# A change to a kernel

A Trainium2 kernel in Tile for eight cores. Each change is traced through the code before it is run; then its result is given, and at the end why.

## The inputs

From the reference program:

~~~python
D_MODEL = 1024
BATCH = 1
SEQ = 512
DEPTH = 1
D_MIX = D_MODEL
W_CONF = D_MIX // 4
W_POOL = D_MIX // 4
W_SCONV = D_MIX // 4
W_ATTN = D_MIX - W_CONF - W_POOL - W_SCONV
CONF_WIDTH = 31
POOL_WINDOWS = (2, 4, 8, 16)
POOL_GROUP = W_POOL // len(POOL_WINDOWS)
SCONV_WIDTH = 3
ATTN_HEAD_DIM = 64
ATTN_HEADS = W_ATTN // ATTN_HEAD_DIM
ATTN_BLOCK = 128
SPLIT_SIZES = (W_CONF, W_CONF, W_POOL, W_SCONV, W_SCONV, W_SCONV, W_ATTN, W_ATTN, W_ATTN)
D_IN = sum(SPLIT_SIZES)
PEER_HEADS = 8
PEER_NKEYS = 128
PEER_EXPERTS = PEER_NKEYS * PEER_NKEYS
PEER_DKEY = 256
PEER_TOPK = 16
PEER_CHUNK = 128
DEEPNORM_ALPHA = (2 * DEPTH) ** 0.25
DEEPNORM_BETA = (8 * DEPTH) ** -0.25
LN_EPS = 1e-5
kernel_name = "hybrid_headgroup_peer_deepnorm"
_first_inputs = setup_float32
_narrow_inputs = setup_float32
~~~

The reference program's inputs, by name, type and shape, before any split over the cores:

~~~text
x: bfloat16 [1, 512, 1024]
w_in: bfloat16 [1, 1024, 2304]
conv_a_w: bfloat16 [1, 31, 256]
conv_a_b: bfloat16 [1, 256]
norm_a_g: bfloat16 [1, 256]
norm_a_b: bfloat16 [1, 256]
pool_w: bfloat16 [1, 4, 64, 64]
pool_scale: bfloat16 [1, 256]
conv_c_w: bfloat16 [1, 3, 256]
w_out: bfloat16 [1, 1024, 1024]
ln1_g: bfloat16 [1, 1024]
ln1_b: bfloat16 [1, 1024]
peer_wq: bfloat16 [1, 1024, 2048]
peer_keys: bfloat16 [1, 8, 2, 128, 128]
peer_u: bfloat16 [1, 16384, 1024]
peer_v: bfloat16 [1, 16384, 1024]
ln2_g: bfloat16 [1, 1024]
ln2_b: bfloat16 [1, 1024]
~~~

## The kernel

This version passes the check below.

~~~python
from contextlib import ExitStack
import numpy as np
import ml_dtypes
import concourse.bass as bass
from concourse import mybir
BF = mybir.dt.bfloat16
F32 = mybir.dt.float32
I32 = mybir.dt.int32
U16 = mybir.dt.uint16
ACT = mybir.ActivationFunctionType
ALU = mybir.AluOpType
AX = mybir.AxisListType
RG = [list(range(8))]
ALPHA = 2.0 ** 0.25
EPS = 1e-5
NU = 4
NC = 54
CHUNKS = [(0, 1, 16, 0), (1, 1, 8, 16), (2, 2, 5, 24), (4, 4, 3, 34), (8, 8, 1, 46)]
ALL8 = ("core_a", "core_b", "hbm")
def input_shard_spec():
    return {
        "peer_u": (None, ALL8, None),
        "peer_v": (None, ALL8, None),
        "peer_wq": (None, None, ALL8),
        "peer_keys": (None, ALL8, None, None, None),
    }
def _consts():
    bf = ml_dtypes.bfloat16
    ident = np.eye(128, dtype=np.float32)
    perm = np.zeros((128, 96), np.float32)
    for j in range(96):
        perm[64 + j if j < 32 else j - 32, j] = 1.0
    a1 = np.float32(bf(ALPHA))
    a2 = np.float32(bf(ALPHA - a1))
    wsel = np.zeros((128, 136), np.float32)
    sel8 = np.zeros((128, 128), np.float32)
    for p in range(128):
        wsel[p, 8 * (p % 16) + 7] = 1.0
        sel8[p % 8, p] = 1.0
    c1 = np.concatenate([ident, perm], axis=1).astype(bf)
    c2 = np.concatenate([a1 * ident, a2 * ident, wsel, sel8], axis=1).astype(bf)
    cp = np.zeros((8, 128, 512 + 256 + 2), np.float32)
    wins = (2, 4, 8, 16)
    for c in range(8):
        q = 64 * c + np.arange(128) % 64
        cp[c, :, :512] = np.where(np.arange(512)[None, :] < q[:, None], 0.0, -1e30)
        for g, w in enumerate(wins):
            for t in range(64):
                cnt = min(64 * c + t + 1, w)
                for s in range(cnt):
                    cp[c, 32 + t - s, 512 + g * 64 + t] += 1.0 / cnt
                cp[c, 32 + t, 512 + g * 64 + t] -= 1.0
        cp[c, :, 768] = 0.0 if c == 0 else 1.0
    comb = np.zeros((128, 128), np.float32)
    for p in range(128):
        comb[p, (p // 8) * 8:(p // 8) * 8 + 8] = 0.125
    cf = np.concatenate([np.float32(ALPHA) * ident, comb], axis=1)
    return c1, c2, cp.astype(bf), cf
def kernel(tc, ins, outs):
    nc = tc.nc
    out = outs[0]
    c1_np, c2_np, cp_np, cf_np = _consts()
    c1_d = nc.inline_tensor(c1_np, name="c_one")
    c2_d = nc.inline_tensor(c2_np, name="c_two")
    cp_d = nc.inline_tensor(cp_np, name="c_pid")
    cf_d = nc.inline_tensor(cf_np, name="c_f32")
    pid = nc.partition_id()
    x = ins["x"]
    def after(inst, dep):
        tc.add_manual_dep(inst.ins, dep.ins.name, mybir.DependencyInfo(mybir.DependencyClass.Sync, mybir.DependencyReason.DATA), reason="load order")
        return inst
    def exchange(dst, src, stream=None, **pattern):
        with tc.collective(replica_groups=RG, shared_outs=[dst], sems=1, stream=stream) as cc_:
            (recv,) = cc_.sems
            inc = cc_.remote_dma_broadcast_einops(dst, src, remote_sem=recv, **pattern)
            cc_.wait_inc(recv, inc, acquire=[dst])
            return cc_.last_trigger
    with ExitStack() as es:
        per = es.enter_context(tc.tile_pool(name="per", bufs=1))
        psA = es.enter_context(tc.tile_pool(name="psA", bufs=4, space=bass.MemoryType.PSUM))
        psF = es.enter_context(tc.tile_pool(name="psF", bufs=4, space=bass.MemoryType.PSUM))
        def pa(shape, dt, name):
            return psA.tile(shape, dt, name=name, tag="A")
        def pf(shape, dt, name):
            return psF.tile(shape, dt, name=name, tag="F")
        c1 = per.tile([128, 224], BF, name="c1")
        c2 = per.tile([128, 520], BF, name="c2")
        cp = per.tile([128, 770], BF, name="cp")
        cf = per.tile([128, 256], F32, name="cf")
        ident = c1[:, 0:128]
        perm = c1[:, 128:224]
        alph = c2[:, 0:256].rearrange("p (a t) -> p a t", a=2)
        wsel = c2[:, 256:392]
        sel8 = c2[0:8, 392:520]
        alphf = cf[:, 0:128]
        comb = cf[:, 128:256]
        wq = per.tile([128, 8, 256], BF, name="wq")
        lng = per.tile([8, 2, 128], BF, name="lng")
        mhalf = per.tile([128, 1], F32, name="mhalf")
        nc.gpsimd.memset(mhalf[:], -0.5)
        epst = per.tile([128, 1], F32, name="epst")
        nc.gpsimd.memset(epst[:], EPS)
        on1 = per.tile([128, 128], BF, name="on1")
        nc.gpsimd.memset(on1[:], 1.0 / 1024)
        fr = es.enter_context(ExitStack())
        upl = es.enter_context(tc.tile_pool(name="upl", bufs=8))
        frp = fr.enter_context(tc.tile_pool(name="frp", bufs=1))
        on2 = frp.tile([128, 128], BF, name="on2")
        nc.gpsimd.memset(on2[:], 1.0 / 256)
        win = frp.tile([128, 8, 2304], BF, name="win")
        wout = frp.tile([128, 8, 1024], BF, name="wout")
        w_in = ins["w_in"][0].rearrange("(k p) c -> p k c", p=128)
        w_o = ins["w_out"][0].rearrange("(k p) c -> p k c", p=128)
        xw = frp.tile([128, 1024], BF, name="xw")
        vec = frp.tile([62, 128], BF, name="vec")
        vec2 = frp.tile([30, 128], BF, name="vec2")
        nc.scalar.dma_start(out=vec[:], in_=ins["conv_a_w"][0].rearrange("k (b c) -> (k b) c", b=2))
        nc.sync.dma_start(out=c1[:], in_=c1_d[:, :])
        nc.sync.dma_start(out=win[:, 0:4, 1792:2304], in_=w_in[:, 0:4, 1792:2304])
        nc.sync.dma_start(out=xw[0:64, :], in_=x[0, bass.ds(pid * 64, 64), :])
        nc.sync.dma_start(out=xw[64:96, :], in_=x[0, bass.ds(((pid + 7) & 7) * 64 + 32, 32), :])
        nc.sync.dma_start(out=win[:, 4:8, 1792:2304], in_=w_in[:, 4:8, 1792:2304])
        rows = [("conv_a_b", 2), ("conv_c_w", 6), ("pool_scale", 2), ("norm_a_g", 2), ("norm_a_b", 2), ("ln1_g", 8), ("ln1_b", 8)]
        off = {}
        r0 = 0
        for nm, n in rows:
            off[nm] = r0
            src = ins[nm][0]
            if len(src.shape) == 2:
                src = src.rearrange("a b -> (a b)")
            nc.gpsimd.dma_start(out=vec2[r0:r0 + n, :], in_=src.rearrange("(r c) -> r c", c=128))
            r0 += n
        nvec = r0
        nc.sync.dma_start(out=win[:, :, 1536:1792], in_=w_in[:, :, 1536:1792])
        nc.sync.dma_start(out=cp[:], in_=cp_d[bass.ds(pid, 1), :, :].rearrange("o p f -> (o p) f"))
        nc.sync.dma_start(out=win[:, :, 0:512], in_=w_in[:, :, 0:512])
        poolw = frp.tile([128, 2, 64], BF, name="poolw")
        kn = frp.tile([128, 2, 128], BF, name="kn")
        un = [upl.tile([128, 2, 1024], BF, name="uv") for i in range(8)]
        u_src = ins["peer_u"][0].rearrange("(i j) d -> j i d", j=128)
        v_src = ins["peer_v"][0].rearrange("(i j) d -> j i d", j=128)
        flag = per.tile([128, 1], F32, name="flag")
        yT = frp.tile([128, 8, 64], BF, name="yT")
        sched = es.enter_context(ExitStack())
        sched.enter_context(tc.manual_schedule(engines={mybir.EngineType.PE}))
        warm = frp.tile([128, 1], F32, name="warm")
        nc.scalar.activation(warm[:], mhalf[:], ACT.Sigmoid)
        pvec = pa([128, 62], BF, "pvec")
        nc.tensor.transpose(pvec[:], vec[:], ident[0:62, 0:62])
        vecT = frp.tile([128, 62], F32, name="vecT")
        nc.vector.tensor_copy(vecT[:], pvec[:])
        xT = frp.tile([128, 8, 96], BF, name="xT")
        px = pa([128, 8, 96], BF, "px")
        for k in range(8):
            nc.tensor.transpose(px[:, k, :], xw[0:96, k * 128:(k + 1) * 128], perm[0:96, :])
        with tc.high_priority():
            nc.vector.tensor_copy(xT[:], px[:])
        xo = xT[:, :, 32:96]
        kv = per.tile([128, 256], BF, name="kv")
        kvg = per.tile([128, 8, 256], BF, name="kvg")
        pk = pa([128, 2, 64], F32, "pk")
        for b in range(2):
            for k in range(8):
                nc.tensor.matmul(pk[:, b, :], lhsT=win[:, k, 1792 + b * 128:1792 + (b + 1) * 128], rhs=xo[:, k, :], start=k == 0, stop=k == 7)
        pv = pa([128, 128], F32, "pv")
        for hf in range(2):
            for k in range(8):
                nc.tensor.matmul(pv[hf * 64:(hf + 1) * 64, :], lhsT=xo[:, k, :], rhs=win[:, k, 2048 + hf * 128:2048 + (hf + 1) * 128], start=k == 0, stop=k == 7)
        with tc.high_priority():
            nc.scalar.copy(kv[:, 0:128], pk[:].rearrange("p b t -> p (b t)"))
            kvc = nc.vector.tensor_copy(kv[:, 128:256], pv[:])
            trig = exchange(kvg[:], kv[:], repeat="R p f -> S p R f")
        after(nc.sync.dma_start(out=win[:, :, 512:1024], in_=w_in[:, :, 512:1024]), kvc)
        order = [nc.sync.dma_start(out=win[:, :, 1024:1536], in_=w_in[:, :, 1024:1536])]
        def load(dst, src):
            order.append(after(nc.sync.dma_start(out=dst, in_=src), order[0]))
        after(order[0], trig)
        order[0] = trig
        load(poolw[:], ins["pool_w"][0].rearrange("(b g) c e -> (g c) b e", g=2))
        load(c2[:], c2_d[:, :])
        for k4 in (3, 2, 1, 0):
            load(wout[:, k4 * 2:k4 * 2 + 2, :], w_o[:, k4 * 2:k4 * 2 + 2, :])
        load(wq[:], ins["peer_wq"][0].rearrange("(k p) c -> p k c", p=128))
        load(kn[:], ins["peer_keys"][0, 0].rearrange("p n c -> n p c"))
        for i in range(NU):
            load(un[i][:], u_src[:, 2 * i:2 * i + 2, :])
        diagc = frp.tile([128, 6, 128], BF, name="diagc")
        pvec2 = pa([128, 30], BF, "pvec2")
        nc.tensor.transpose(pvec2[:, 0:nvec], vec2[0:nvec, :], ident[0:nvec, 0:nvec])
        vecT2 = per.tile([128, 30], F32, name="vecT2")
        nc.vector.tensor_copy(vecT2[:, 0:nvec], pvec2[:, 0:nvec])
        nc.vector.tensor_copy(flag[:], cp[:, 768:769])
        diag = frp.tile([128, 62, 128], BF, name="diag")
        dord = [(k, b) for b in range(2) for k in range(31)]
        for n, (k, b) in enumerate(dord):
            r = k * 2 + b
            if n % 5 < 3:
                nc.vector.tensor_scalar(diag[:, r, :], ident, vecT[:, r:r + 1], None, ALU.mult)
            else:
                nc.scalar.mul(diag[:, r, :], ident, vecT[:, r:r + 1])
        def vcol(nm, b):
            return vecT2[:, off[nm] + b:off[nm] + b + 1]
        for r in range(6):
            nc.vector.tensor_scalar(diagc[:, r, :], ident, vcol("conv_c_w", r), None, ALU.mult)
        qT = frp.tile([128, 2, 64], BF, name="qT")
        pq = pa([128, 2, 64], F32, "pq")
        for b in range(2):
            for k in range(8):
                nc.tensor.matmul(pq[:, b, :], lhsT=win[:, k, 1536 + b * 128:1536 + (b + 1) * 128], rhs=xo[:, k, :], start=k == 0, stop=k == 7)
        nc.scalar.copy(qT[:], pq[:])
        pzs = []
        for g in range(2):
            pz = pf([128, 512], F32, "pz")
            nc.tensor.matmul(pz[:], lhsT=ident, rhs=cp[:, 0:512], start=True, stop=False)
            pzs.append(pz)
        def proj(col, name, t0=0):
            ps = pa([128, 2, 96 - t0], F32, name)
            for b in range(2):
                for k in range(8):
                    nc.tensor.matmul(ps[:, b, :], lhsT=win[:, k, col + b * 128:col + (b + 1) * 128], rhs=xT[:, k, t0:96], start=k == 0, stop=k == 7)
            return ps
        pag = proj(256, "pag")
        pav = proj(0, "pav")
        sg = frp.tile([128, 2, 96], F32, name="sg")
        nc.scalar.activation(sg[:], pag[:], ACT.Sigmoid)
        uT = frp.tile([128, 2, 96], BF, name="uTc")
        nc.vector.tensor_tensor(uT[:], pav[:], sg[:], ALU.mult)
        nc.vector.tensor_scalar(uT[:, :, 0:32], uT[:, :, 0:32], flag[:], None, ALU.mult)
        pc = pa([128, 2, 64], F32, "pc")
        def conv(b):
            for k in range(31):
                nc.tensor.matmul(pc[:, b, :], lhsT=diag[:, k * 2 + b, :], rhs=uT[:, b, 2 + k:66 + k], start=k == 0, stop=k == 30)
        conv(0)
        for g in range(2):
            for hh in range(2):
                nc.tensor.matmul(pzs[g][hh * 64:(hh + 1) * 64, :], lhsT=qT[hh * 64:(hh + 1) * 64, g, :], rhs=kvg[hh * 64:(hh + 1) * 64, :, g * 64:(g + 1) * 64], start=False, stop=True)
        conv(1)
        wT = frp.tile([128, 8, 128], BF, name="wT")
        ws, stays = [], []
        with tc.high_priority():
            for g in range(2):
                beta = frp.tile([128, 512], F32, name=f"beta{g}")
                stay = frp.tile([128, 512], F32, name=f"stay{g}")
                S = frp.tile([128, 513], F32, name=f"S{g}")
                nc.gpsimd.memset(S[:, 512:513], 1.0)
                nc.scalar.activation(stay[:], pzs[g][:], ACT.Sigmoid, scale=-0.125)
                nc.scalar.activation(beta[:], pzs[g][:], ACT.Sigmoid, scale=0.125)
                nc.vector.tensor_tensor_scan(S[:, 0:512][:, ::-1], stay[:, ::-1], stay[:, ::-1], 1.0, ALU.mult, ALU.min)
                w = frp.tile([128, 512], BF, name=f"w{g}")
                (nc.gpsimd if g == 0 else nc.vector).tensor_tensor(w[:], beta[:], S[:, 1:513], ALU.mult)
                ws.append(w)
                stays.append(stay)
        def variance(ps, tmp):
            nc.vector.tensor_copy(tmp[:, 2], ps[:, 0])
            nc.vector.tensor_tensor(tmp[:, 0], tmp[:, 2], tmp[:, 2], ALU.mult)
            nc.vector.tensor_tensor(tmp[:, 1], ps[:, 1], tmp[:, 0], ALU.subtract)
            nc.vector.tensor_scalar(tmp[:, 1], tmp[:, 1], 0.0, EPS, ALU.max, ALU.add)
        def newton_rsqrt(tmp):
            r, v_, t = tmp[:, 0], tmp[:, 1], tmp[:, 3]
            nc.vector.tensor_scalar(r.bitcast(I32), v_.bitcast(I32), 1, None, ALU.logical_shift_right)
            nc.vector.tensor_scalar(r.bitcast(I32), r.bitcast(I32), -1.0, float(0x5F3759DF), ALU.mult, ALU.add)
            for _ in range(2):
                nc.vector.tensor_tensor(t, r, r, ALU.mult)
                nc.vector.scalar_tensor_tensor(t, t, -0.5, v_, ALU.mult, ALU.mult)
                nc.vector.scalar_tensor_tensor(r, t, 1.5, r, ALU.add, ALU.mult)
            return r
        hf = frp.tile([128, 2, 64], F32, name="hf")
        hb = frp.tile([128, 2, 2, 64], BF, name="hb")
        for b in range(2):
            nc.scalar.activation(hf[:, b], pc[:, b], ACT.Identity, bias=vcol("conv_a_b", b))
            nc.scalar.activation(hb[:, b, 1], pc[:, b], ACT.Square, bias=vcol("conv_a_b", b))
        nc.gpsimd.tensor_copy(hb[:, :, 0], hf[:])
        pp = pa([96, 256], F32, "pp")
        for k in range(8):
            nc.tensor.matmul(pp[:], lhsT=xT[:, k, :], rhs=win[:, k, 512:768], start=k == 0, stop=k == 7)
        pin = frp.tile([96, 256], BF, name="pin")
        nc.vector.tensor_copy(pin[:], pp[:])
        psta = pa([128, 2, 64], F32, "psta")
        for b in range(2):
            nc.tensor.matmul(psta[:].rearrange("p a t -> p (a t)"), lhsT=on2[:], rhs=hb[:, b].rearrange("p a t -> p (a t)"), start=b == 0, stop=b == 1)
        tma = frp.tile([128, 4, 64], F32, name="tma")
        variance(psta, tma)
        rsa = newton_rsqrt(tma)
        bc2 = [128, 2, 64]
        nc.vector.tensor_tensor(hf[:], hf[:], tma[:, 2].unsqueeze(1).to_broadcast(bc2), ALU.subtract)
        nc.vector.tensor_tensor(hf[:], hf[:], rsa.unsqueeze(1).to_broadcast(bc2), ALU.mult)
        zs = frp.tile([128, 2, 2, 64], F32, name="zs")
        for b in range(2):
            g, bb = vcol("norm_a_g", b), vcol("norm_a_b", b)
            nc.scalar.activation(zs[:, 0, b, :], hf[:, b], ACT.Sigmoid, bias=bb, scale=g)
            nc.vector.tensor_scalar(zs[:, 1, b, :], hf[:, b], g, bb, ALU.mult, ALU.add)
        nc.vector.tensor_tensor(yT[:, 0:2, :], zs[:, 0], zs[:, 1], ALU.mult)
        nc.scalar.activation(warm[:], zs[:, 0, 1, 0:1], ACT.Sqrt)
        for g in range(2):
            pw = pa([128, 8, 128], BF, "pw")
            for R in range(8):
                nc.tensor.transpose(pw[g * 64:(g + 1) * 64, R, :], ws[g][:, R * 64:(R + 1) * 64], ident)
            with tc.high_priority():
                nc.scalar.copy(wT[g * 64:(g + 1) * 64, 0:4], pw[g * 64:(g + 1) * 64, 0:4])
                nc.vector.tensor_copy(wT[g * 64:(g + 1) * 64, 4:8], pw[g * 64:(g + 1) * 64, 4:8])
        pch = proj(768, "pch")
        chs = frp.tile([128, 2, 96], BF, name="chs")
        nc.scalar.copy(chs[:], pch[:])
        ppo = pa([128, 2, 64], F32, "ppo")
        for g in range(4):
            hh, b = g % 2, g // 2
            nc.tensor.matmul(ppo[hh * 64:(hh + 1) * 64, b, :], lhsT=pin[:, g * 64:(g + 1) * 64], rhs=cp[0:96, 512 + g * 64:512 + (g + 1) * 64], start=True, stop=True)
        pooled = frp.tile([128, 2, 64], BF, name="pooled")
        nc.vector.tensor_copy(pooled[:], ppo[:])
        pgc = proj(1280, "pgc")
        cc = frp.tile([128, 2, 96], BF, name="cc")
        nc.vector.tensor_tensor(cc[:], pgc[:], chs[:], ALU.mult)
        nc.vector.tensor_scalar(cc[:, :, 0:32], cc[:, :, 0:32], flag[:], None, ALU.mult)
        pgb = proj(1024, "pgb", 32)
        gbs = frp.tile([128, 2, 64], F32, name="gbs")
        nc.scalar.copy(gbs[:], pgb[:])
        for g in range(2):
            po = pa([128, 128], F32, "po")
            for R in range(8):
                nc.tensor.matmul(po[:], lhsT=kvg[g * 64:(g + 1) * 64, R, 128:256], rhs=wT[g * 64:(g + 1) * 64, R, :], start=R == 0, stop=R == 7)
            nc.scalar.copy(yT[0:64, 6 + g, :], po[0:64, 0:64])
            nc.vector.tensor_copy(yT[64:128, 6 + g, :], po[64:128, 64:128])
        pcc = pa([128, 2, 64], F32, "pcc")
        for b in range(2):
            for k in range(3):
                nc.tensor.matmul(pcc[:, b, :], lhsT=diagc[:, 2 * k + b, :], rhs=cc[:, b, 30 + k:94 + k], start=k == 0, stop=k == 2)
        nc.vector.tensor_tensor(yT[:, 4:6, :], pcc[:], gbs[:], ALU.mult)
        pmx = pa([128, 2, 64], F32, "pmx")
        for g in range(4):
            hh, b = g % 2, g // 2
            nc.tensor.matmul(pmx[hh * 64:(hh + 1) * 64, b, :], lhsT=poolw[hh * 64:(hh + 1) * 64, b, :], rhs=pooled[hh * 64:(hh + 1) * 64, b, :], start=True, stop=True)
        for b in range(2):
            nc.vector.tensor_scalar(yT[:, 2 + b, :], pmx[:, b, :], vcol("pool_scale", b), None, ALU.mult)
        pms = [pf([128, 4, 64], F32, f"pm{h}") for h in range(2)]
        for h in range(2):
            for a in range(2):
                nc.tensor.matmul(pms[h][:], lhsT=alph[:, a, :], rhs=xT[:, 4 * h:4 * h + 4, 32:96], start=a == 0, stop=False)
        for k in (6, 7, 4, 5, 2, 3, 0, 1):
            for d in range(8):
                nc.tensor.matmul(pms[d // 4][:, d % 4, :], lhsT=wout[:, k, d * 128:(d + 1) * 128], rhs=yT[:, k, :], start=False, stop=k == 1 and d % 4 == 3)
        mb = stays[0][:].bitcast(BF).rearrange("p (a d t) -> p a d t", d=8, a=2)
        nrm = per.tile([128, 8, 64], F32, name="nrm")
        x1T = per.tile([128, 8, 64], BF, name="x1T")
        x1g = [per.tile([128, 8, 256], BF, name=f"x1g{h}") for h in range(2)]
        pst1 = [pa([128, 64], F32, f"pst1{a}") for a in range(2)]
        tm1 = per.tile([128, 4, 64], F32, name="tm1")
        bc8 = [128, 4, 64]
        hsl = [slice(0, 4), slice(4, 8)]
        with tc.high_priority():
            for h in range(2):
                sq = nc.scalar.activation(mb[:, 1, hsl[h]], pms[h][:], ACT.Square)
                nc.vector.tensor_copy(mb[:, 0, hsl[1 - h]], pms[1 - h][:])
            for a in range(2):
                for n, d in enumerate((4, 5, 6, 7, 0, 1, 2, 3) if a == 0 else range(8)):
                    nc.tensor.matmul(pst1[a][:], lhsT=on1[:], rhs=mb[:, a, d], start=n == 0, stop=n == 7)
            mean, m2, var, rs1 = tm1[:, 0], tm1[:, 1], tm1[:, 2], tm1[:, 3]
            nc.vector.tensor_copy(mean, pst1[0][:])
            nc.vector.tensor_tensor(m2, mean, mean, ALU.mult)
            nc.vector.tensor_tensor(var, pst1[1][:], m2, ALU.subtract)
            vop = nc.vector.tensor_scalar(var, var, 0.0, EPS, ALU.max, ALU.add)
            sqr = nc.scalar.activation(m2, var, ACT.Sqrt)
            trig1 = None
            for h in range(2):
                after(nc.vector.tensor_tensor(nrm[:, hsl[h]], pms[h][:], mean.unsqueeze(1).to_broadcast(bc8), ALU.subtract), vop)
                if h == 0:
                    nc.vector.reciprocal(rs1, m2)
                (nc.gpsimd if h else nc.vector).tensor_tensor(nrm[:, hsl[h]], nrm[:, hsl[h]], rs1.unsqueeze(1).to_broadcast(bc8), ALU.mult)
                for d in range(4 * h, 4 * h + 4):
                    g, bb = vcol("ln1_g", d), vcol("ln1_b", d)
                    if d in (0, 1, 2, 4, 5):
                        x1c = nc.vector.tensor_scalar(x1T[:, d], nrm[:, d], g, bb, ALU.mult, ALU.add)
                    else:
                        nc.scalar.activation(x1T[:, d], nrm[:, d], ACT.Identity, bias=bb, scale=g)
                trig1 = exchange(x1g[h][:], x1T[:, hsl[h]].rearrange("p k t -> p (k t)"), repeat="R p f -> S p R f", stream=f"x{h}")
        def x1gv(k):
            return x1g[k // 4][:].rearrange("p r (k t) -> p k r t", k=4)[:, k % 4]
        for i in range(NU, 8):
            after(nc.sync.dma_start(out=un[i][:], in_=u_src[:, 2 * i:2 * i + 2, :]), trig1)
        after(nc.sync.dma_start(out=cf[:], in_=cf_d[:, :]), trig1)
        for n, nm in enumerate(["ln2_g", "ln2_b"]):
            after(nc.sync.dma_start(out=lng[:, n, :], in_=ins[nm][0].rearrange("(c d) -> c d", c=8)), trig1)
        x1f = per.tile([128, 4, 16, 8], F32, name="x1f")
        for d in range(8):
            nc.gpsimd.tensor_scalar(x1f[:, :, :, d], nrm[:, d].rearrange("p (g t) -> p g t", g=4), vcol("ln1_g", d), vcol("ln1_b", d), ALU.mult, ALU.add)
        uTt = per.tile([128, 16, 8, 128], BF, name="uTt")
        kT = per.tile([128, 2, 128], BF, name="kT")
        def utrans(i):
            pu = (pf if i < 2 * NU and i % 2 else pa)([128, 8, 128], BF, "pu")
            for k in range(8):
                nc.tensor.transpose(pu[:, k, :], un[i // 2][:, i % 2, k * 128:(k + 1) * 128], ident)
            if i < 2 * NU and i not in (0, 1, 4, 6):
                cp_ = nc.vector.tensor_copy(uTt[:, i], pu[:])
            else:
                cp_ = nc.scalar.copy(uTt[:, i], pu[:])
            if i < 2 * NU:
                after(cp_, sq if i == 0 else sqr if i == 1 else x1c)
        pkt = pa([128, 2, 128], BF, "pkt")
        for e in range(2):
            nc.tensor.transpose(pkt[:, e, :], kn[:, e, :], ident)
        nc.scalar.copy(kT[:], pkt[:])
        for i in range(2 * NU):
            utrans(i)
        pe = es.enter_context(ExitStack())
        hT = per.tile([128, 16, 512], BF, name="hT")
        def p1(i):
            ph = pa([128, 512], F32, "ph")
            for k in range(8):
                nc.tensor.matmul(ph[:], lhsT=uTt[:, i, k, :], rhs=x1gv(k), start=k == 0, stop=k == 7)
            nc.scalar.activation(hT[:, i, :], ph[:], ACT.Gelu_apprx_tanh)
        q2 = per.tile([128, 2, 512], BF, name="q2")
        for p in range(2):
            pqq = pa([128, 512], F32, "pqq")
            for k in range(8):
                nc.tensor.matmul(pqq[:], lhsT=wq[:, k, p * 128:(p + 1) * 128], rhs=x1gv(k), start=k == 0, stop=k == 7)
            with tc.high_priority():
                if p == 0:
                    nc.scalar.copy(q2[:, p, :], pqq[:])
                else:
                    nc.vector.tensor_copy(q2[:, p, :], pqq[:])
        p1(0)
        pscs = [pf([128, 4, 128], F32, f"psc{n}") for n in range(2)]
        for tb in range(4):
            for p in range(2):
                nc.tensor.matmul(pscs[tb // 2][:, tb % 2 * 2 + p, :], lhsT=q2[:, p, tb * 128:(tb + 1) * 128], rhs=kT[:, p, :], start=True, stop=True)
        fr.close()
        pe = es.enter_context(tc.tile_pool(name="pe", bufs=1, reuse_waits="tile"))
        pe2 = es.enter_context(tc.tile_pool(name="pe2", bufs=2, reuse_waits="tile"))
        kcode = pe.tile([128, 8, 128], I32, name="kcode")
        ccode = pe.tile([128, 4, NC], I32, name="ccode")
        nc.gpsimd.iota(kcode[:], pattern=[[0, 8], [1, 128]], base=0, channel_multiplier=0)
        nc.gpsimd.iota(ccode[:], pattern=[[0, 4], [1, NC]], base=0, channel_multiplier=0)
        iot = pe.tile([128, 128, 16], BF, name="iot")
        nc.gpsimd.iota(iot[:], pattern=[[1, 128], [0, 16]], base=0, channel_multiplier=0, allow_small_or_imprecise_dtypes=True)
        hp = es.enter_context(ExitStack())
        hp.enter_context(tc.high_priority())
        sc = pe.tile([128, 8, 128], F32, name="sc")
        for n in range(2):
            s = slice(n * 4, (n + 1) * 4)
            nc.vector.scalar_tensor_tensor(sc[:, s].bitcast(I32), pscs[n][:].bitcast(I32), -128, kcode[:, s], ALU.bitwise_and, ALU.bitwise_or)
        top = pe.tile([128, 8, 16], F32, name="top")
        for e in range(8):
            sc2 = pe.tile([128, 128], F32, name=f"sc2_{e % 2}")
            nc.vector.max(top[:, e, 0:8], sc[:, e, :])
            nc.vector.match_replace(sc2[:], top[:, e, 0:8], sc[:, e, :], -3e38)
            nc.vector.max(top[:, e, 8:16], sc2[:])
        top4 = top[:].rearrange("p (h s) k -> p h s k", s=2)
        idi = pe.tile([128, 8, 16], I32, name="idi")
        nc.vector.tensor_scalar(idi[:], top[:].bitcast(I32), 127, None, ALU.bitwise_and)
        idi4 = idi[:].rearrange("p (h s) k -> p h s k", s=2)
        lst = pe.tile([128, 2, 4, 16], F32, name="lst")
        nc.vector.tensor_scalar(lst[:, 0], idi4[:, :, 0, :], 128.0, 8192.0, ALU.mult, ALU.add)
        nc.vector.tensor_copy(lst[:, 1], idi4[:, :, 1, :])
        cand = pe.tile([128, 4, NC], F32, name="cand")
        pay = pe.tile([128, 4, NC], F32, name="pay")
        for (a0, na, nb, o) in CHUNKS:
            sh = [128, 4, na, nb]
            dst = cand[:, :, o:o + na * nb].rearrange("p h (a b) -> p h a b", b=nb)
            nc.vector.tensor_tensor(dst, top4[:, :, 0, a0:a0 + na].unsqueeze(3).to_broadcast(sh), top4[:, :, 1, 0:nb].unsqueeze(2).to_broadcast(sh), ALU.add)
            dst = pay[:, :, o:o + na * nb].rearrange("p h (a b) -> p h a b", b=nb)
            nc.gpsimd.tensor_tensor(dst, lst[:, 0, :, a0:a0 + na].unsqueeze(3).to_broadcast(sh), lst[:, 1, :, 0:nb].unsqueeze(2).to_broadcast(sh), ALU.add)
        cu = pe.tile([128, 4, NC], F32, name="cu")
        nc.vector.scalar_tensor_tensor(cu[:].bitcast(I32), cand[:].bitcast(I32), -64, ccode[:], ALU.bitwise_and, ALU.bitwise_or)
        m1 = pe.tile([128, 4, 16], F32, name="m1")
        cu2 = pe.tile([128, 4, NC], F32, name="cu2")
        for h in range(4):
            nc.vector.max(m1[:, h, 0:8], cu[:, h, :])
            nc.vector.match_replace(cu2[:, h, :], m1[:, h, 0:8], cu[:, h, :], -3e38)
            nc.vector.max(m1[:, h, 8:16], cu2[:, h, :])
        key = pe.tile([128, 4, NC], F32, name="key")
        key16 = key[:].rearrange("p h n -> p (h n)").bitcast(U16).rearrange("p (n two) -> p n two", two=2)
        keyb = key[:].rearrange("p h n -> p (h n)").bitcast(BF).rearrange("p (n two) -> p n two", two=2)
        sub = pe.tile([128, 4, NC], F32, name="sub")
        nc.vector.tensor_tensor(sub[:], cu[:], m1[:, :, 0:1].to_broadcast([128, 4, NC]), ALU.subtract)
        nc.scalar.activation(keyb[:, :, 0], sub[:].rearrange("p h n -> p (h n)"), ACT.Exp)
        msk = pe.tile([128, 4, NC], F32, name="msk")
        nc.vector.tensor_tensor(msk[:], cu[:], m1[:, :, 15:16].to_broadcast([128, 4, NC]), ALU.is_ge)
        nc.vector.tensor_tensor(key16[:, :, 1], msk[:].rearrange("p h n -> p (h n)"), pay[:].rearrange("p h n -> p (h n)"), ALU.mult)
        m2 = pe.tile([128, 4, 16], F32, name="m2")
        key2 = pe.tile([128, 4, NC], F32, name="key2")
        for h in range(4):
            nc.vector.max(m2[:, h, 0:8], key[:, h, :])
            nc.vector.match_replace(key2[:, h, :], m2[:, h, 0:8], key[:, h, :], -3e38)
            nc.vector.max(m2[:, h, 8:16], key2[:, h, :])
        m2f = m2[:].rearrange("p h k -> p (h k)")
        m2b = m2f.bitcast(BF).rearrange("p (n two) -> p n two", two=2)
        m2i = m2f.bitcast(I32)
        ij = pe.tile([128, 2, 64], I32, name="ij")
        nc.vector.tensor_scalar(ij[:, 0, :], m2i, 23, 255, ALU.logical_shift_right, ALU.bitwise_and)
        nc.vector.tensor_scalar(ij[:, 1, :], m2i, 16, 127, ALU.logical_shift_right, ALU.bitwise_and)
        trip = pe.tile([128, 4, 3, 16], BF, name="trip")
        nc.vector.tensor_scalar(trip[:, :, 0, :], ij[:, 0, :].rearrange("p (h k) -> p h k", h=4), -64.0, None, ALU.add)
        nc.vector.tensor_copy(trip[:, :, 1, :], ij[:, 1, :].rearrange("p (h k) -> p h k", h=4))
        z = pe.tile([128, 2, 4], F32, name="z")
        e4 = m2b[:, :, 0].rearrange("p (h k) -> p h k", h=4)
        nc.vector.tensor_reduce(z[:, 0, :], e4, AX.X, ALU.add)
        nc.vector.reciprocal(z[:, 1, :], z[:, 0, :])
        nc.vector.tensor_tensor(trip[:, :, 2, :], e4, z[:, 1, :].unsqueeze(2).to_broadcast([128, 4, 16]), ALU.mult)
        hp.close()
        for i in range(2 * NU, 13):
            utrans(i)
            p1(i - 2 * NU + 1)
        utrans(13)
        utrans(14)
        ptr = pa([48, 4, 128], BF, "ptr")
        for tb in range(4):
            nc.tensor.transpose(ptr[:, tb, :], trip[:, tb].rearrange("p c k -> p (c k)"), ident)
        trs = pe.tile([48, 512], BF, name="trs")
        nc.vector.tensor_copy(trs[:], ptr[:].rearrange("p b t -> p (b t)"))
        tr = pe.tile([128, 3, 64], BF, name="tr")
        with tc.collective(replica_groups=RG, shared_outs=[tr[:]], sems=1) as cc_:
            (recv,) = cc_.sems
            tot = 0
            for c in range(3):
                tot += cc_.remote_dma_broadcast_einops(tr[:, c, :], trs[c * 16:(c + 1) * 16, :], remote_sem=recv, rearrange="R k (S t) -> S (R k) t")
            trig_tr = cc_.last_trigger
            cc_.wait_inc(recv, tot, acquire=[tr[:]])
        p1(6)
        utrans(15)
        vs = []
        for i in range(8):
            t = upl.tile([128, 2, 1024], BF, name="uv")
            ld = nc.sync.dma_start(out=t[:], in_=v_src[:, 2 * i:2 * i + 2, :])
            if i > 5:
                after(ld, trig_tr)
            vs.append(t)
        for i in range(7, 10):
            p1(i)
        grs = [pe.tile([128, 8, 256], BF, name=f"gr{g}") for g in range(4)]
        ABs = {}
        def onehots(g):
            At = pe2.tile([128, 128, 16], BF, name="At")
            Bt = pe2.tile([128, 128, 16], BF, name="Bt")
            sh = [128, 128, 16]
            def bc(c):
                return tr[:, c, g * 16:(g + 1) * 16].unsqueeze(1).to_broadcast(sh)
            nc.vector.tensor_tensor(Bt[:], iot[:], bc(1), ALU.is_equal)
            nc.vector.tensor_tensor(At[:], iot[:], bc(0), ALU.is_equal)
            nc.vector.tensor_tensor(At[:], At[:], bc(2), ALU.mult)
            ABs[g] = At, Bt
        def gates(g):
            At, Bt = ABs[g]
            gs = pe2.tile([128, 128, 16], BF, name="gs")
            for t4 in range(4):
                pg = pa([128, 4, 128], F32, "pg")
                for t in range(4):
                    nc.tensor.matmul(pg[:, t, :], lhsT=Bt[:, :, t4 * 4 + t], rhs=At[:, :, t4 * 4 + t], start=True, stop=True)
                dst = gs[:, :, t4 * 4:(t4 + 1) * 4].rearrange("p i t -> p t i")
                if t4 % 2 == 0:
                    nc.scalar.copy(dst, pg[:])
                else:
                    nc.vector.tensor_copy(dst, pg[:])
            exchange(grs[g][:], gs[:].rearrange("p (s i) t -> p s (i t)", s=8), rearrange="R p S f -> S p R f", stream=f"g{g}")
        hv = hT[:].rearrange("p i (r t) -> p i r t", r=8)
        lnb2 = pe.tile([128, 2, 128], F32, name="lnb2")
        ags, fgs = {}, {}
        def act_gate(g):
            ag = pe2.tile([128, 16, 8, 16], BF, name="ag")
            grv = grs[g][:].rearrange("p r (i t) -> p i r t", i=16)
            for i in range(16):
                nc.vector.tensor_tensor(ag[:, i], hv[:, i, :, g * 16:(g + 1) * 16], grv[:, i], ALU.mult)
            ags[g] = ag
        def ph2(g, hooks):
            pfo = [pf([128, 512], F32, f"pfo{n}") for n in range(2 if g < 3 else 1)]
            fs = pe2.tile([128, 2, 512], BF, name="fs")
            def mm(i, n):
                nc.tensor.matmul(pfo[n][:], lhsT=ags[g][:, i].rearrange("p r t -> p (r t)"), rhs=vs[i // 2][:, i % 2, n * 512:(n + 1) * 512], start=i == 0, stop=i == 15)
            def evac(n):
                if n == 0:
                    nc.vector.tensor_copy(fs[:, n], pfo[n][:])
                else:
                    nc.scalar.copy(fs[:, n], pfo[n][:])
            if g < 3:
                for i in range(16):
                    if i in hooks:
                        hooks[i]()
                    for n in range(2):
                        mm(i, n)
                for n in range(2):
                    evac(n)
                fg = pe2.tile([128, 8, 128], BF, name="fg")
                exchange(fg[:], fs[:].rearrange("p n f -> p (n f)"), rearrange="R (S p) (c f) -> S (p c) R f", sizes={"c": 8}, stream=f"f{g}")
                fgs[g] = fg
            else:
                fgs[g] = []
                pfe = [pf([128, 256], F32, f"pfe{n}") for n in range(2)]
                for n in range(2):
                    for i in range(16):
                        if 16 * n + i in hooks:
                            hooks[16 * n + i]()
                        if n == 0:
                            mm(i, 0)
                            continue
                        for e in range(2):
                            nc.tensor.matmul(pfe[e][:], lhsT=ags[g][:, i].rearrange("p r t -> p (r t)"), rhs=vs[i // 2][:, i % 2, 512 + e * 256:768 + e * 256], start=i == 0, stop=i == 15)
                    if n == 0:
                        evac(0)
                    else:
                        nc.scalar.copy(fs[:, 1, 0:256], pfe[0][:])
                        nc.vector.tensor_copy(fs[:, 1, 256:512], pfe[1][:])
                    fg = pe.tile([128, 512], BF, name=f"fgl{n}")
                    trig_last[0] = exchange(fg[:], fs[:, n], rearrange="R (S p) f -> S (R p) f", stream=f"f{g}{n}")
                    fgs[g].append(fg[:])
        trig_last = [None]
        y2s, mvs = {}, {}
        def red(g):
            py = pa([128, 128], F32, "py")
            nc.tensor.matmul(py[:], lhsT=x1f[:, g].rearrange("p t c -> p (t c)"), rhs=alphf, start=True, stop=g < 3)
            st2 = pe2.tile([128, 6], F32, name="st2")
            mv2 = pe2.tile([128, 8], F32, name="mv2")
            if g < 3:
                ys = pe2.tile([128, 128], F32, name="ys")
                nc.vector.tensor_reduce(ys[:], fgs[g][:].rearrange("p r f -> p f r"), AX.X, ALU.add)
                nc.vector.tensor_tensor(ys[:], py[:], ys[:], ALU.add)
            else:
                ys = py
                for c in range(8):
                    nc.tensor.matmul(py[:], lhsT=wsel[:, 7 - c:135 - c], rhs=fgs[g][c // 4][:, c % 4 * 128:(c % 4 + 1) * 128], start=False, stop=c == 7)
            with tc.high_priority():
                nc.vector.bn_stats(st2[:], ys[:])
                nc.vector.bn_aggr(mv2[:, 0:2], st2[:])
                nc.vector.scalar_tensor_tensor(mv2[:, 1:2], mv2[:, 0:1], mv2[:, 0:1], mv2[:, 1:2], ALU.mult, ALU.add)
            y2s[g], mvs[g] = ys, mv2
        def norm(g):
            py, mv2 = y2s[g], mvs[g]
            y2 = pe2.tile([128, 128], F32, name="y2")
            pst = pa([128, 2], F32, "pst")
            nc.tensor.matmul(pst[:], lhsT=comb, rhs=mv2[:, 0:2], start=True, stop=True)
            with tc.high_priority():
                nc.vector.tensor_copy(mv2[:, 2:4], pst[:])
                nc.vector.scalar_tensor_tensor(mv2[:, 4:5], mv2[:, 2:3], mv2[:, 2:3], mv2[:, 3:4], ALU.mult, ALU.subtract)
                nc.scalar.activation(mv2[:, 5:6], mv2[:, 4:5], ACT.Sqrt, bias=epst[:], scale=-1.0)
                nc.vector.reciprocal(mv2[:, 6:7], mv2[:, 5:6])
                nc.vector.scalar_tensor_tensor(y2[:], py[:], mv2[:, 2:3], lnb2[:, 0, :], ALU.subtract, ALU.mult)
                o = pe2.tile([128, 128], BF, name="o")
                nc.vector.scalar_tensor_tensor(o[:], y2[:], mv2[:, 6:7], lnb2[:, 1, :], ALU.mult, ALU.add)
                og = pe2.tile([64, 8, 256], BF, name="og")
                exchange(og[:], o[:], repeat="R (p e) f -> S p R (e f)", sizes={"e": 2}, stream=f"o{g}")
            dst = out[0].rearrange("(r g t) (c d) -> g (t c) r d", r=8, g=4, c=4)
            def store():
                st = nc.sync.dma_start(out=dst[g], in_=og[:])
                if g == 2:
                    after(st, trig_last[0])
            return store
        pln = pa([128, 256], F32, "pln")
        nc.tensor.matmul(pln[:], lhsT=sel8, rhs=lng[:].rearrange("c n d -> c (n d)"), start=True, stop=True)
        nc.scalar.copy(lnb2[:].rearrange("p n d -> p (n d)"), pln[:])
        with tc.high_priority():
            onehots(0)
        gates(0)
        onehots(1)
        p1(10)
        p1(11)
        gates(1)
        onehots(2)
        p1(12)
        p1(13)
        gates(2)
        onehots(3)
        p1(14)
        p1(15)
        warm2 = pe.tile([128, 1], F32, name="warm2")
        nc.scalar.activation(warm2[:], hT[:, 15, 0:1], ACT.Sqrt, scale=0.0)
        act_gate(0)
        act_gate(1)
        stores = {}
        def fin(g):
            def f():
                stores[g] = norm(g)
            return f
        ph2(0, {2: lambda: gates(3)})
        act_gate(2)
        ph2(1, {8: lambda: red(0), 12: fin(0)})
        stores[0]()
        act_gate(3)
        ph2(2, {8: lambda: red(1), 12: fin(1)})
        stores[1]()
        ph2(3, {14: lambda: red(2), 23: fin(2)})
        stores[2]()
        red(3)
        fin(3)()
        stores[3]()
~~~

## The check

Each version is built for the chip and then run in the instruction-level simulator with its race detector on. The run must end, and the outputs must be finite and agree with the reference within bounds. A version can fail by a data race, a semaphore race, a deadlock, NaN or inf, wrong values, a read of memory that it has not written, or a refusal by the build. The simulator fills memory that was never written with NaN and refuses most reads of bytes that still belong to an earlier tile. Tile gives a tile its slot at its first write; tiles of one tag take their slots in the order in which the code first writes them, while other ready work may be reordered; a deadlock over slots is found when the kernel is built.

## Change 1, to the kernel above

~~~diff
--- before.py
+++ after.py
@@ -140,6 +140,10 @@
         u_src = ins["peer_u"][0].rearrange("(i j) d -> j i d", j=128)
         v_src = ins["peer_v"][0].rearrange("(i j) d -> j i d", j=128)
         flag = per.tile([128, 1], F32, name="flag")
+        kcode = per.tile([128, 128], I32, name="kcode")
+        ccode = per.tile([128, NC], I32, name="ccode")
+        nc.gpsimd.iota(kcode[:], pattern=[[1, 128]], base=0, channel_multiplier=0)
+        nc.gpsimd.iota(ccode[:], pattern=[[1, NC]], base=0, channel_multiplier=0)
         yT = frp.tile([128, 8, 64], BF, name="yT")
         sched = es.enter_context(ExitStack())
         sched.enter_context(tc.manual_schedule(engines={mybir.EngineType.PE}))
@@ -381,7 +385,8 @@
             after(nc.sync.dma_start(out=lng[:, n, :], in_=ins[nm][0].rearrange("(c d) -> c d", c=8)), trig1)
         x1f = per.tile([128, 4, 16, 8], F32, name="x1f")
         for d in range(8):
-            nc.gpsimd.tensor_scalar(x1f[:, :, :, d], nrm[:, d].rearrange("p (g t) -> p g t", g=4), vcol("ln1_g", d), vcol("ln1_b", d), ALU.mult, ALU.add)
+            xf = nc.gpsimd.tensor_scalar(x1f[:, :, :, d], nrm[:, d].rearrange("p (g t) -> p g t", g=4), vcol("ln1_g", d), vcol("ln1_b", d), ALU.mult, ALU.add)
+            after(xf, trig1)
         uTt = per.tile([128, 16, 8, 128], BF, name="uTt")
         kT = per.tile([128, 2, 128], BF, name="kT")
         def utrans(i):
@@ -425,18 +430,15 @@
         fr.close()
         pe = es.enter_context(tc.tile_pool(name="pe", bufs=1, reuse_waits="tile"))
         pe2 = es.enter_context(tc.tile_pool(name="pe2", bufs=2, reuse_waits="tile"))
-        kcode = pe.tile([128, 8, 128], I32, name="kcode")
-        ccode = pe.tile([128, 4, NC], I32, name="ccode")
-        nc.gpsimd.iota(kcode[:], pattern=[[0, 8], [1, 128]], base=0, channel_multiplier=0)
-        nc.gpsimd.iota(ccode[:], pattern=[[0, 4], [1, NC]], base=0, channel_multiplier=0)
         iot = pe.tile([128, 128, 16], BF, name="iot")
-        nc.gpsimd.iota(iot[:], pattern=[[1, 128], [0, 16]], base=0, channel_multiplier=0, allow_small_or_imprecise_dtypes=True)
+        iot_i = nc.gpsimd.iota(iot[:], pattern=[[1, 128], [0, 16]], base=0, channel_multiplier=0, allow_small_or_imprecise_dtypes=True)
+        after(iot_i, trig1)
         hp = es.enter_context(ExitStack())
         hp.enter_context(tc.high_priority())
         sc = pe.tile([128, 8, 128], F32, name="sc")
         for n in range(2):
             s = slice(n * 4, (n + 1) * 4)
-            nc.vector.scalar_tensor_tensor(sc[:, s].bitcast(I32), pscs[n][:].bitcast(I32), -128, kcode[:, s], ALU.bitwise_and, ALU.bitwise_or)
+            nc.vector.scalar_tensor_tensor(sc[:, s].bitcast(I32), pscs[n][:].bitcast(I32), -128, kcode[:].unsqueeze(1).to_broadcast([128, 4, 128]), ALU.bitwise_and, ALU.bitwise_or)
         top = pe.tile([128, 8, 16], F32, name="top")
         for e in range(8):
             sc2 = pe.tile([128, 128], F32, name=f"sc2_{e % 2}")
@@ -459,7 +461,7 @@
             dst = pay[:, :, o:o + na * nb].rearrange("p h (a b) -> p h a b", b=nb)
             nc.gpsimd.tensor_tensor(dst, lst[:, 0, :, a0:a0 + na].unsqueeze(3).to_broadcast(sh), lst[:, 1, :, 0:nb].unsqueeze(2).to_broadcast(sh), ALU.add)
         cu = pe.tile([128, 4, NC], F32, name="cu")
-        nc.vector.scalar_tensor_tensor(cu[:].bitcast(I32), cand[:].bitcast(I32), -64, ccode[:], ALU.bitwise_and, ALU.bitwise_or)
+        nc.vector.scalar_tensor_tensor(cu[:].bitcast(I32), cand[:].bitcast(I32), -64, ccode[:].unsqueeze(1).to_broadcast([128, 4, NC]), ALU.bitwise_and, ALU.bitwise_or)
         m1 = pe.tile([128, 4, 16], F32, name="m1")
         cu2 = pe.tile([128, 4, NC], F32, name="cu2")
         for h in range(4):
@@ -505,7 +507,7 @@
         for tb in range(4):
             nc.tensor.transpose(ptr[:, tb, :], trip[:, tb].rearrange("p c k -> p (c k)"), ident)
         trs = pe.tile([48, 512], BF, name="trs")
-        nc.vector.tensor_copy(trs[:], ptr[:].rearrange("p b t -> p (b t)"))
+        ptr_c = nc.vector.tensor_copy(trs[:], ptr[:].rearrange("p b t -> p (b t)"))
         tr = pe.tile([128, 3, 64], BF, name="tr")
         with tc.collective(replica_groups=RG, shared_outs=[tr[:]], sems=1) as cc_:
             (recv,) = cc_.sems
@@ -526,6 +528,10 @@
         for i in range(7, 10):
             p1(i)
         grs = [pe.tile([128, 8, 256], BF, name=f"gr{g}") for g in range(4)]
+        def touch(ap):
+            after(nc.vector.memset(ap, 0), ptr_c)
+        for g in range(4):
+            touch(grs[g][0:1, 0, 0:1])
         ABs = {}
         def onehots(g):
             At = pe2.tile([128, 128, 16], BF, name="At")
@@ -578,6 +584,7 @@
                 for n in range(2):
                     evac(n)
                 fg = pe2.tile([128, 8, 128], BF, name="fg")
+                touch(fg[0:1, 0, 0:1])
                 exchange(fg[:], fs[:].rearrange("p n f -> p (n f)"), rearrange="R (S p) (c f) -> S (p c) R f", sizes={"c": 8}, stream=f"f{g}")
                 fgs[g] = fg
             else:
@@ -598,6 +605,7 @@
                         nc.scalar.copy(fs[:, 1, 0:256], pfe[0][:])
                         nc.vector.tensor_copy(fs[:, 1, 256:512], pfe[1][:])
                     fg = pe.tile([128, 512], BF, name=f"fgl{n}")
+                    touch(fg[0:1, 0:1])
                     trig_last[0] = exchange(fg[:], fs[:, n], rearrange="R (S p) f -> S (R p) f", stream=f"f{g}{n}")
                     fgs[g].append(fg[:])
         trig_last = [None]
@@ -634,6 +642,7 @@
                 o = pe2.tile([128, 128], BF, name="o")
                 nc.vector.scalar_tensor_tensor(o[:], y2[:], mv2[:, 6:7], lnb2[:, 1, :], ALU.mult, ALU.add)
                 og = pe2.tile([64, 8, 256], BF, name="og")
+                touch(og[0:1, 0, 0:1])
                 exchange(og[:], o[:], repeat="R (p e) f -> S p R (e f)", sizes={"e": 2}, stream=f"o{g}")
             dst = out[0].rearrange("(r g t) (c d) -> g (t c) r d", r=8, g=4, c=4)
             def store():
@@ -674,7 +683,7 @@
         act_gate(3)
         ph2(2, {8: lambda: red(1), 12: fin(1)})
         stores[1]()
-        ph2(3, {14: lambda: red(2), 23: fin(2)})
+        ph2(3, {14: lambda: red(2), 27: fin(2)})
         stores[2]()
         red(3)
         fin(3)()
~~~

### Trace

1. The hunks, in the order of the diff:
   - `kcode` becomes `per.tile([128, 128], I32)` and `ccode` `per.tile([128, NC], I32)`. Both are filled by gpsimd iota before `yT`.
   - Each of the eight `x1f` writes gains `after(xf, trig1)`.
   - The old `[128, 8, 128]` and `[128, 4, NC]` tiles leave `pe`; the `iot` iota gains `after(iot_i, trig1)`.
   - The `sc` operand becomes `kcode[:].unsqueeze(1).to_broadcast([128, 4, 128])`.
   - The `cu` operand becomes a broadcast `ccode`.
   - The `trs` copy is named `ptr_c`.
   - `touch` is defined and applied to one element of each of the four `grs` tiles.
   - `touch` is applied to `fg`, to each `fgl{n}` and to `og` before their exchanges.
   - The hook `fin(2)` moves from 23 to 27.

2. Codes. The old iota pattern `[[0, 8], [1, 128]]` gave 0..127 in every block; the new one gives 0..127 once, and the middle step 0 repeats it for blocks 0..3. For n=0 and n=1 the same four copies are read, which equals the old slice `kcode[:, s]`. `ccode` gives 0..53 for each of four heads, also equal. In the `sc` instruction one input is PSUM and the other SBUF; in `cu`, `cand` and `ccode` are both SBUF and start at partition 0, so the quadrant hazard does not arise. The integer dtypes are unchanged. The iotas write every byte read, under the same names. Values close.

3. Is there room for the two new `per` tiles? `per` and `upl` live beside `frp` until `fr.close()`, so the first phase has to hold all three. Bytes per partition, padded to 32:
   - `per` before the change: c1 448, c2 1056, cp 1568, cf 1024, wq 4096, lng 512, mhalf, epst and flag 96, on1 256, kv 512, kvg 4096, vecT2 128, nrm 2048, x1T 1024, x1g 8192, tm1 1024, x1f 2048, uTt 32768, kT 512, hT 16384, q2 2048. Running totals: 9056 through on1, 13792 through vecT2, 28128 through x1f, 79840 in all.
   - `upl`: 8 slots of 2·1024·2 = 4096, or 32768. Running total 112608.

4. `frp` bytes: on2 256, win 36864, wout 16384, xw 2048, vec and vec2 512, poolw 256, kn 512, yT 1024, which makes 57856. Then warm 32, vecT 256, xT 1536, diagc 1536, diag 15872, which makes 77088. Then qT 256, sg 768, uTc 384, wT 2048, which makes 80544. The pairs beta 4096, stay 4096, S 4160 (2052 padded to 2080, twice) and w 2048 make 94944. Last, hf 512, hb 512, pin 512, tma 1024, zs 1024, chs 384, pooled 256, cc 384, gbs 512 make 100064.
   The first phase therefore totals 112608 + 100064 = 212672 bytes before the change.

5. The limit: the Trainium skill's SBUF page gives 224 KiB active less 16 KiB of DMA-descriptor scratch on trn2, about 208 KiB, which is 212992 bytes. The passing kernel fits with 320 bytes left. The line `mb = stays[0][:].bitcast(BF)` reuses a dead buffer, which agrees with a layout that is full.
   The change adds kcode 128·4 = 512 and ccode 54·4 = 216, padded to 224: 736 bytes. The new total is 213408, over the limit by 416. Without padding the sum is 212556 + 728 = 213284, still over by 292.

6. Could some of the sum not be live together? `hT` is in `per` and is first written by `p1(0)`, which stands before `fr.close()`. `uTt`, `x1g` and `q2` are also in `per` and are written before that close. All tags in `per` and `frp` are distinct names with `bufs=1`, so none shares a slot. The 4960 bytes removed from `pe` do not help: `pe` opens only after `frp` closes. The one opening left is a builder that overlays a late `per` tile on finished `frp` tiles before `frp` closes; no printed line shows that. The overflow stands on the printed allocations.

7. The second phase: `pe` loses kcode 4096 and ccode 864, and `frp` is gone. The largest terms there are `grs` 16384, `iot` 4096, `sc` 4096 and, in `pe2`, twice At, Bt, gs, ag and og at 4096 each. Roughly 40 KB plus 52 KB take the place of 100064 bytes, so only the first phase is at issue.

8. Do the new `after` edges close a cycle? `trig1` depends on `x1T`, which depends on `nrm` and the norms; nothing there reads `x1f` or `iot`. `x1f` is first read in `red(0)` and `iot` in `onehots(0)`, both after the x1 exchanges. For d=0 and d=7 alike, the wait is on a trigger already issued upstream. No cycle.

9. Do the touches race with remote writes or block? For `grs`, `touch(grs[g][0:1, 0, 0:1])` is traced before `exchange(grs[g][:], ...)`, which names the tile in `shared_outs`, so the local write is recorded ahead of the collective's claim. For `fg` at g=0, 1, 2 the two slots cycle: the third touch waits for the release of g=0, whose reader is `red(0)`, hooked at i=8 of `ph2(1)`, and that precedes the end of `ph2(2)`. `og` at g=2 needs the store of g=0, `stores[0]()`, traced before `ph2(2)`. Each `fgl{n}` has its own slot. The memset is DVE on SBUF at partition 0, a legal operand. `ptr_c` depends only on `trip` through the PE transpose, and no touch feeds it. Each exchange overwrites the touched element, so the zero does not survive into a result.

10. Hook 27 is `16 * n + i` with n=1, i=11. `fin(2)` still follows `red(2)` at 14 (n=0, i=14). `stores[2]()` comes after `ph2(3)` returns, so `stores[2]` exists and `trig_last[0]` is set. The `pst` tile takes one rotating `A` slot, evacuated on DVE with no dependence on the later matmuls. The move is sound.

11. Weighing: codes, edges, touches and the hook close. The one standing fault is the first-phase SBUF total, 213408 against 212992 bytes, met when the kernel is built and independent of schedule. The uncertainty is the exact limit and whether the allocator overlays anything. The forecast is a refusal by the build for lack of space.

Verdict before the run: the build refuses it (chance of passing: 27 in 100).

### Result

The version was refused by the build.

~~~text
ValueError: Not enough space for pool "frp" with 97.71875 kb per partition, max_allocated=0 in MemoryType.SB. There was 97.15625 kb per partition left
Pool allocated at kernel.py:122
~~~

## Trying a fix

Steps 3 to 5 found this: `frp` needs 97.71875 kb, step 4's 100064 bytes, and 97.15625 kb, 99488 bytes, remain beside `per` and `upl`. A repair must free 576 bytes while keeping early codes; `gbs` can follow dead `sg`, and `chs` dead `uT`, since the PE order already separates them.

~~~diff
--- before.py
+++ after.py
@@ -226,7 +226,7 @@
         pag = proj(256, "pag")
         pav = proj(0, "pav")
-        sg = frp.tile([128, 2, 96], F32, name="sg")
+        sg = frp.tile([128, 2, 96], F32, name="sg", tag="sgb")
         nc.scalar.activation(sg[:], pag[:], ACT.Sigmoid)
-        uT = frp.tile([128, 2, 96], BF, name="uTc")
+        uT = frp.tile([128, 2, 96], BF, name="uTc", tag="uch")
         nc.vector.tensor_tensor(uT[:], pav[:], sg[:], ALU.mult)
         nc.vector.tensor_scalar(uT[:, :, 0:32], uT[:, :, 0:32], flag[:], None, ALU.mult)
@@ -304,5 +304,5 @@
                 nc.vector.tensor_copy(wT[g * 64:(g + 1) * 64, 4:8], pw[g * 64:(g + 1) * 64, 4:8])
         pch = proj(768, "pch")
-        chs = frp.tile([128, 2, 96], BF, name="chs")
+        chs = frp.tile([128, 2, 96], BF, name="chs", tag="uch")
         nc.scalar.copy(chs[:], pch[:])
         ppo = pa([128, 2, 64], F32, "ppo")
@@ -317,5 +317,5 @@
         nc.vector.tensor_scalar(cc[:, :, 0:32], cc[:, :, 0:32], flag[:], None, ALU.mult)
         pgb = proj(1024, "pgb", 32)
-        gbs = frp.tile([128, 2, 64], F32, name="gbs")
+        gbs = frp.tile([128, 2, 64], F32, name="gbs", tag="sgb")
         nc.scalar.copy(gbs[:], pgb[:])
         for g in range(2):
~~~

Sharing saves 512 + 384 = 896 bytes, so `frp` needs 99168 of 99488. `sg` dies when `uT` is made, and both convolutions precede `pch` and `pgb` on the PE, so neither slot wait can close a cycle. What remains is a fault the refusal hid, in the touches before the exchanges or in the new trigger edges; both look ordered in the code, so a pass is likely. Chance of passing: 83 in 100.

The patched version passed the check.

The run confirms that sharing two slots removes the shortage, and that the codes, touches, edges and hook pass beside it; it was not run on a chip. The patch cures the fault for the check. Its two slot waits add no order that `uT` and the PE order did not already give, and no part of the change is given up. No hunk was tested alone. Sharing for `gbs` alone frees 512 bytes and for `chs` alone 384, so the 576 bytes need both.

## Why change 1 failed

The rule, that a pool's whole size must fit in what is left per partition, comes from the message. Before the change both codes stood in `pe`, which opens only after `fr.close()`. That kept them out of the phase that holds `per`, `upl` and `frp` together, and left 160 bytes spare there. The change puts 736 bytes more into `per`, so `frp` is 576 bytes short.

On a chip. The build refuses this version, so no program exists and nothing reaches a chip.

The trace in hindsight. The forecast was right, by the right cause. Steps 3 to 5 decided it.

Step 5 is false in "The passing kernel fits with 320 bytes left": the message implies 160, and "over the limit by 416" is 576. It also has "Without padding the sum is 212556 + 728 = 213284, still over by 292": the padding totals 228 bytes, so 212444 + 728 = 213172, over the assumed limit by 180.

The 160-byte gap between 212992 and the space the message implies, if `per` and `upl` hold 113344, is not explained by printed lines. The result settles the doubt of step 6 about overlaying.

To carry over. When a change moves tiles from a pool opened after another has closed into a pool that lives beside it, add up the padded bytes of every pool alive in the earlier phase. Bytes saved in the later pool do not count there.
